# A change to a kernel

A Trainium2 kernel in raw Bass. Each change is traced through the code before it is run; then its result is given, and at the end why.

## The inputs

From the reference program:

~~~python
D_MODEL = 1024
BATCH = 1
SEQ = 256
DEPTH = 2
DEC_BATCH = 8
DEC_SEQ = 4
PAST_LEN = 1024
PAGE_SIZE = 128
N_A_LAYERS = DEPTH // 2
N_B_LAYERS = DEPTH - N_A_LAYERS
EPS = 1e-6
NEG = -1e30
CHUNK = 128
D_AV = 2 * D_MODEL
A_GROUPS = 8
A_GROUP_DIM = D_AV // A_GROUPS
HEAD_DIM = 64
WINDOWS = (128, 512, 2048)
DILATIONS = (1, 4, 16)
N_GROUPS_B = len(WINDOWS)
HPG = 4
N_HEADS_B = N_GROUPS_B * HPG
ATT_W = N_HEADS_B * HEAD_DIM
PEER_HEADS = 8
N_KEYS = 128
N_EXPERTS = N_KEYS * N_KEYS
D_QUERY = 256
D_HALF = D_QUERY // 2
PEER_TOPK = 16
PEER_BLOCK = 256
kernel_name = "yoco_gmlp_dilated_peer_step"
_drawn_inputs = setup_inputs
def setup_inputs(seed: int = 0) -> dict:
    key = jax.random.key(seed)
    ks = jax.random.split(key, 24)
    f32 = jnp.float32
    def nrm(k, shape, scale):
        return jax.random.normal(k, shape, f32) * scale
    def gain(k, shape):
        return 1.0 + 0.05 * jax.random.normal(k, shape, f32)
    lens = [min(w, PAST_LEN) for w in WINDOWS]
    return {
        'x_prompt': nrm(ks[0], (BATCH, SEQ, D_MODEL), 1.0),
        'x_sample': nrm(ks[1], (DEC_BATCH, DEC_SEQ, D_MODEL), 1.0),
        'cache_kv_w128': nrm(ks[2], (DEC_BATCH, lens[0], 2, HPG, HEAD_DIM), 1.0),
        'cache_kv_w512': nrm(ks[3], (DEC_BATCH, lens[1], 2, HPG, HEAD_DIM), 1.0),
        'cache_kv_w2048': nrm(ks[4], (DEC_BATCH, lens[2], 2, HPG, HEAD_DIM), 1.0),
        'a_norm': gain(ks[5], (N_A_LAYERS, D_MODEL)),
        'a_w_in': nrm(ks[6], (N_A_LAYERS, D_MODEL, 2 * D_AV), D_MODEL ** -0.5),
        'a_v_norm': gain(ks[7], (N_A_LAYERS, D_AV)),
        'a_w_s': nrm(ks[8], (N_A_LAYERS, A_GROUPS, CHUNK, CHUNK), 0.5 * CHUNK ** -0.5),
        'a_b_s': 1.0 + 0.1 * jax.random.normal(ks[9], (N_A_LAYERS, A_GROUPS, CHUNK), f32),
        'a_w_out': nrm(ks[10], (N_A_LAYERS, D_AV, D_MODEL), D_AV ** -0.5),
        'kv_norm': gain(ks[11], (D_MODEL,)),
        'w_kv': nrm(ks[12], (D_MODEL, 2 * ATT_W), D_MODEL ** -0.5),
        'b_norm': gain(ks[13], (N_B_LAYERS, D_MODEL)),
        'b_w_q': nrm(ks[14], (N_B_LAYERS, D_MODEL, ATT_W), D_MODEL ** -0.5),
        'b_w_o': nrm(ks[15], (N_B_LAYERS, ATT_W, D_MODEL), ATT_W ** -0.5),
        'ffn_norm': gain(ks[16], (DEPTH, D_MODEL)),
        'peer_w_q': nrm(ks[17], (DEPTH, D_MODEL, PEER_HEADS * D_QUERY), D_MODEL ** -0.5),
        'peer_sub_keys': nrm(ks[18], (DEPTH, 2, N_KEYS, D_HALF), D_HALF ** -0.5),
        'peer_u': nrm(ks[19], (DEPTH, N_EXPERTS, D_MODEL), D_MODEL ** -0.5),
        'peer_v': nrm(ks[20], (DEPTH, N_EXPERTS, D_MODEL), PEER_HEADS ** -0.5),
        'final_norm': gain(ks[21], (D_MODEL,)),
    }
def setup_inputs(seed=0):
    import zlib
    import numpy as np
    out = dict(_drawn_inputs(seed))
    spreads = {}
    factors = {'b_norm': 3.868}
    for name, (base, spread) in spreads.items():
        noise = np.random.default_rng([zlib.crc32(name.encode()), seed]).standard_normal(out[name].shape)
        drawn = base * np.exp(spread * noise) if base else spread * noise
        out[name] = __import__('jax').numpy.asarray(drawn.astype(out[name].dtype))
    for name, factor in factors.items():
        out[name] = (out[name] * factor).astype(out[name].dtype)
    return out
~~~

## The kernel

This version passes the check below. Parts that the changes do not touch are left out, as marked.

~~~python
from contextlib import ExitStack
import numpy as np
import concourse.bass as bass
from concourse import mybir
F32 = mybir.dt.float32
F16 = mybir.dt.float16
F32R = mybir.dt.float32r
U32 = mybir.dt.uint32
ACT = mybir.ActivationFunctionType
ALU = mybir.AluOpType
AXX = mybir.AxisListType.X
P = 128
D = 1024
DC = D // P
NPROMPT, NB, NS = 256, 8, 4
NSAMP = NB * NS
T = NPROMPT + NSAMP
TILES = [(0, 128), (128, 128), (256, 32)]
EPS = 1e-6
DAV = 2 * D
FC = DAV // P
AG = 8
# ... lines 23 to 26 left out
NK = 128
NQ = 4
EQ = NK // NQ
GT = 8
# ... lines 31 to 33 left out
WINDOWS_OF_GATES = [(0, 15), (3, 15), (0, 15), (0, 15)]
# ... lines 35 to 39 left out
NG, HPG, HD = 3, 4, 64
# ... lines 41 to 48 left out
CS = [1, 4, 4]
COFF = [0, 256, 1280]
KV = 2304
SCOLS = sum(CK) + NG * NSAMP
BLK = 2048
R = 4
HBLK = BLK // 2
# ... lines 56 to 61 stand in the diff
          ("up", 3, None, (2, [], {h: [h] for h in range(8)})), ("down", 2, 3, None),
          ("down", 3, None, (3, [0, 1, 2], {0: [3], 1: [4, 5], 2: [6], 3: [7]}))]
BIG = -3.0e38
TO_ACT = [("v", 12), ("u", FC), ("s0", 9), ("U0", NK), ("qn", 2), ("k", AC), ("vn", 9), ("sp", 2), ("pp", 20),
          ("s1", 9), ("U1", NK)]
TO_DVE = [("gate", FC), ("wo", DC), ("q0", HP), ("e0", 3), ("V0", NQ * DC),
          ("qb", AC), ("qk", 48), ("sc", 3), ("ps", 24), ("ob", DC), ("q1", HP), ("e1", 3),
          ("V1", NQ * DC)]
MEAN_BANK = {1: 7, 2: 3, 3: 3, 4: 3, 5: 7}
def due(done, of, q):
    first, last = WINDOWS_OF_GATES[q]
    return min(GR, max(0, (16 * done - first * of) * GR // ((last - first) * of)))
def gated_after(q):
    out = {h: [] for h in range(EQ + 1)}
    for it in range(2):
# ... lines 77 to 83 left out
    at, out = 0, {}
# ... lines 85 to 88 left out
def build(nc, i, o):
    A0, D0 = starts(TO_ACT), starts(TO_DVE)
    with ExitStack() as ctx:
        def sem(name):
            return ctx.enter_context(nc.semaphore(name))
        cursor = {"at": (nc.sbuf_base + 31) // 32 * 32}
        def at_address(name, at, shape, dt=F32):
            return nc.alloc_sbuf_tensor_at(name, shape, dt, offset=at)
# ... lines 97 to 102 left out
        ring, ring_at = place("ring", [P, R, BLK])
        w_lo = at_address("w_lo", ring_at, [P, 2 * R, HBLK], F32R)
        wide, wide_at = place("wide", [P, 16 * T])
# ... lines 106 to 111 left out
        eh_hi = at_address("eh_hi", early_at, [P, DC, T], F32R)
        eh_lo = at_address("eh_lo", early_at + 4 * DC * T, [P, DC, T], F32R)
        ew_hi = at_address("ew_hi", early_at + 8 * DC * T, [P, HI_SLOTS, HBLK], F32R)
        C_lo = at_address("C_lo", big_at, [P, 2, EQ, T], F32R)
        stat, _ = place("stat", [P, 16])
# ... lines 117 to 125 left out
        hots, hots_at = place("hots", [P, 1664])
        work = at_address("work", hots_at, [P, 5632])
        C_hi, shared_at = place("C_hi", [P, EQ, T], F32R)
        cursor["at"] = hots_at + 4 * 5632
        hT, _ = place("hT", [P, DC, T])
        rs, _ = place("rs", [P, 3, T])
        slots, slots_at = place("slots", [P, 3, T])
        q_lo = at_address("q_lo", slots_at, [NSAMP, AW], F32R)
        skT, _ = place("skT", [P, 2, 2, NK])
        sbias, _ = place("sbias", [P, SCOLS])
        q_hi, _ = place("q_hi", [NSAMP, AW], F32R)
        cursor["at"] = max(cursor["at"], shared_at + 4 * EQ * T)
        assert cursor["at"] <= nc.sbuf_usable_end
        ps = ctx.enter_context(nc.psum_tensor("ps", [P, 8, 512], F32))
        def view(t, at, *shape, parts=P):
            n = int(np.prod(shape))
            v = t[0:parts, at:at + n]
            if len(shape) == 1:
                return v
            names = "abcd"[:len(shape)]
# ... lines 146 to 151 stand in the diff
        bss = view(big, DAV + AG * P, AG, NSAMP)
        wsp = view(big, 3328, AG, P)
        wss = view(big, 4352, AG, NSAMP)
        maskp = view(big, 4608, P)
        masks = view(big, 4736, NSAMP)
        iota = view(big, 15872, P)
        qT = view(wide, 0, HP, T)
        S2 = view(mid, 0, 2, HP * NK)
        Ssam = view(mid, 2 * HP * NK, 2 * SH, NK)
        S = view(big, EQ * T, HP, NK)
        cand = view(big, EQ * T + 2048, PH, TOP * TOP)
        eq = view(big, EQ * T + 4096, PH * TOP, TOP)
# ... lines 164 to 177 left out
        C = view(big, 0, 2, EQ, T)
# ... lines 179 to 196 left out
        gained_in_wide = squares_in_wide
        root_cols = warm[:, 5:8]
        hv = at_address("hv", hots_at, [P, DC, 2 * T], F32R)
        qn = slots[0:NSAMP].rearrange("p a b -> p (a b)")[:, 0:AW]
        landed = [sem(f"landed{r}") for r in range(R)]
        blocks_begun = sem("blocks_begun")
        x_loaded = [sem(f"x_loaded{k}") for k in range(NX)]
        consts_loaded, mix_loaded = sem("consts_loaded"), sem("mix_loaded")
        act_full, act_free = sem("act_full"), sem("act_free")
        dve_full, dve_free = sem("dve_full"), sem("dve_free")
        ones_set = sem("ones_set")
        x_ready = sem("x_ready")
# ... lines 209 to 214 stand in the diff
        hi_made, lo_made = sem("hi_made"), sem("lo_made")
        halves_begun = sem("halves_begun")
        ehi_made, elo_made, ehalves_begun = sem("ehi_made"), sem("elo_made"), sem("ehalves_begun")
        eh_hi_made, eh_lo_made = sem("eh_hi_made"), sem("eh_lo_made")
        h_hi_made, h_lo_made = sem("h_hi_made"), sem("h_lo_made")
        C_hi_made, C_lo_made = sem("C_hi_made"), sem("C_lo_made")
        sub_keys_loaded, sbias_loaded = sem("sub_keys_loaded"), sem("sbias_loaded")
        v_square, v_ready, ws_ready, ug_ready = sem("v_square"), sem("v_ready"), sem("ws_ready"), sem("ug_ready")
        exp_in, exp_out = sem("exp_in"), sem("exp_out")
        slot_ready = sem("slot_ready")
        hot_ready = sem("hot_ready")
        gate_full, gate_free = sem("gate_full"), sem("gate_free")
        dstep = sem("dstep")
        q_parts = sem("q_parts")
        samples_full, samples_moved = sem("samples_full"), sem("samples_moved")
        samples_turned, samples_out = sem("samples_turned"), sem("samples_out")
        masks_cleared = sem("masks_cleared")
        vc_loaded, dist_loaded = sem("vc_loaded"), sem("dist_loaded")
        k_landed = [sem(f"k_landed{b}") for b in range(NB)]
        k_used = sem("k_used")
        sm_in, sm_exp, sm_out = sem("sm_in"), sem("sm_exp"), sem("sm_out")
        pp_in, pp_exp, pp_out = sem("pp_in"), sem("pp_exp"), sem("pp_out")
        moved = sem("moved")
        av_saved, kv_saved, out_done = sem("av_saved"), sem("kv_saved"), sem("out_done")
        block = ctx.enter_context(nc.Block())
        @block.sync
        def _(sp):
# ... lines 242 to 245 left out
            for name in ("w_in_v", "w_in_u", "w_out", "peer_q0", "U0", "V0", "w_q", "w_k", "w_v",
# ... lines 247 to 250 left out
                if name.startswith("U"):
# ... lines 252 to 258 left out
                    for s, b0 in order:
                        with sp.Fori(0, per // R) as it:
                            for r in range(R):
                                sp.wait_ge(blocks_begun, it * R + (n + r - R + 2))
                                sp.dma_start(ring[:, r, :], s[it * R + (b0 + r)]).then_inc(landed[r], 16)
                        n += per
                    continue
                for b in range(src.shape[0]):
                    if n >= R:
                        sp.wait_ge(blocks_begun, n - R + 2)
                    sp.dma_start(ring[:, n % R, :], src[b]).then_inc(landed[n % R], 16)
                    n += 1
        @block.gpsimd
        def _(pool):
# ... lines 273 to 280 left out
            pool.dma_start(wsp, i["wsp"]).then_inc(mix_loaded, 16)
            pool.dma_start(wss[0:NSAMP], i["wss"]).then_inc(mix_loaded, 16)
            pool.dma_start(maskp, i["maskp"]).then_inc(mix_loaded, 16)
            pool.dma_start(masks[0:NSAMP], i["masks"]).then_inc(mix_loaded, 16)
            pool.wait_ge(v_ready, 1)
            pool.dma_start(o["a_v_prompt"], v[:, 1, :]).then_inc(av_saved, 16)
            pool.dma_start(o["a_v_sample"], v[0:NSAMP, 2, :]).then_inc(av_saved, 16)
# ... lines 288 to 300 left out
            pool.wait_ge(dve_free, D0["qb"] + AC)
# ... lines 302 to 305 left out
            pool.wait_ge(act_free, A0["sp"])
            pool.dma_start(o["kT"], ak).then_inc(kv_saved, 16)
            pool.dma_start(o["v_prompt"], av[:, 0:2, :]).then_inc(kv_saved, 16)
            pool.dma_start(o["v_sample"], av[0:NSAMP, 2, :]).then_inc(kv_saved, 16)
            for c in (0, DC // 2):
                pool.wait_ge(h_ready, 4 * DC + c + DC // 2)
                pool.dma_start(o["yT"][:, c:c + DC // 2, :], hT[:, c:c + DC // 2, :]).then_inc(out_done, 16)
# ... lines 313 to 316 left out
        def _(pe):
            state = {"block": 0, "half": 0}
            def arrived(n, i4=None, rounds=0):
                want = 16 * (n // R + 1)
                pe.wait_ge(landed[n % R], want if i4 is None else i4 * (16 * rounds) + want)
                return n % R
            def act_bank(stage, k):
                if k < 4:
                    if A0[stage] > 0:
                        pe.wait_ge(act_free, A0[stage])
                else:
                    pe.wait_ge(act_free, A0[stage] + k - 3)
                return k % 4
            def dve_bank(stage, k):
                if k < 4:
                    if D0[stage] > 0:
                        pe.wait_ge(dve_free, D0[stage])
                else:
                    pe.wait_ge(dve_free, D0[stage] + k - 3)
                return 4 + k % 4
            def mean_square(nth):
                if nth < 5:
                    pe.wait_ge(squares_added, nth)
                    pe.matmul(ps[:, MEAN_BANK[nth], 0:T], ones[:], rs[:, 1, :], start=True, stop=True).then_inc(mean_full, 1)
                    return
                src = hT
                for c in range(DC):
# ... lines 344 to 379 stand in the diff
                        pe.wait_ge(elo_made, e0 + h + 1 if it is None else it * 8 + (e0 + h + 1))
                        pe.wait_ge(dve_free, d0 + h - 3 if it is None else it * 8 + (d0 + h - 3))
                        for c in range(DC):
                            if it is None and h == 0:
                                pe.wait_ge(eh_lo_made, (layer + 1) * DC + c + 1)
                            at = slice(c * P, (c + 1) * P)
                            out = ps[:, 4 + h % 4, 0:T]
                            one = pe.matmul(out, ew_hi[:, h % HI_SLOTS, at], eh_hi[:, c, :], start=(c == 0), stop=False)
                            two = pe.matmul(out, ew_hi[:, h % HI_SLOTS, at], eh_lo[:, c, :], start=False, stop=False)
                            three = pe.matmul(out, w_lo[:, h % (2 * R), at], eh_hi[:, c, :],
                                              start=False, stop=(c == DC - 1))
                            if c == 0:
                                if h % 2 == 0:
                                    one.then_inc(blocks_begun, 1)
                                two.then_inc(ehalves_begun, 1)
                            if c == DC - 1:
                                three.then_inc(dve_full, 1)
                        if it is None and h == 1:
                            mean_square(2 + 2 * layer)
                eight(None)
                with pe.Fori(1, 2) as it:
# ... lines 401 to 408 left out
            for fg in range(4):
                if fg >= 2:
                    pe.wait_ge(act_free, 3 * (fg - 1))
                for hf in range(4):
                    n = 4 * fg + hf
                    pe.wait_ge(elo_made, n + 1)
                    for m, (t0, tn) in enumerate(TILES):
                        out = ps[0:tn, 3 * (fg % 2) + m, :]
                        for cc in range(2):
# ... lines 418 to 420 left out
                            at = slice(cc * 512, (cc + 1) * 512)
                            one = pe.matmul(out, value_weights(c, m, False), ew_hi[:, n % HI_SLOTS, at],
                                            start=(c == 0), stop=False)
                            two = pe.matmul(out, value_weights(c, m, False), w_lo[:, n % (2 * R), at],
                                            start=False, stop=False)
                            last = pe.matmul(out, value_weights(c, m, True), ew_hi[:, n % HI_SLOTS, at],
                                             start=False, stop=(c == DC - 1))
                            if m == 0 and cc == 0:
                                if n % 2 == 0:
                                    one.then_inc(blocks_begun, 1)
                                two.then_inc(ehalves_begun, 1)
                        if hf == 3:
                            last.then_inc(act_full, 1)
                    if n == 1:
                        mean_square(1)
                    if n == 3:
                        pe.wait_ge(root_made, 1)
                        for mm, (tt, tnn) in enumerate(TILES):
# ... lines 439 to 464 stand in the diff
                project_queries(layer)
                pe.wait_ge(dve_free, D0[f"q{layer}"] + HP)
                pe.wait_ge(sub_keys_loaded, 16 * (layer + 1))
                for m, (t0, tn) in enumerate(TILES):
                    for g4 in range(4):
                        if m < 2 or g4 == 0:
                            b = act_bank(f"s{layer}", 4 * m + g4)
                        rows = slice(0, P) if m < 2 else slice(32 * g4, 32 * g4 + tn)
                        for j in range(4):
                            hp = 4 * g4 + j
                            last = pe.matmul(ps[rows, b, j * NK:(j + 1) * NK], qT[:, hp, t0:t0 + tn],
                                             skT[:, layer, hp % 2, :], start=True, stop=True)
                        if m < 2 or g4 == 3:
                            last.then_inc(act_full, 1)
                def slot_transposes():
                    for m in range(3):
                        pe.wait_ge(slot_ready, layer + 1)
                        b = dve_bank(f"e{layer}", m)
# ... lines 483 to 490 left out
                        last.then_inc(dve_full, 1)
# ... lines 492 to 503 left out
                def up_whole(q):
                    n0 = state["block"]
                    k0 = A0[f"U{layer}"] + q * EQ
                    pe.wait_ge(act_free, A0[f"U{layer}"])
                    with pe.Fori(0, 2) as it:
                        for bl in range(8):
                            r = arrived(n0 + bl, it, 2)
                            for j in range(2 * bl, 2 * bl + 2):
                                pe.wait_ge(act_free, it * 16 + (k0 + j - 3))
                                for c in range(DC):
# ... lines 514 to 516 left out
                                    if c == 0 and j % 2 == 0:
                                        last.then_inc(blocks_begun, 1)
                                last.then_inc(act_full, 1)
                    state["block"] += EQ // 2
                def product(out, h, tile, hi, lo, start, stop):
                    at = slice(tile * P, (tile + 1) * P)
                    one = pe.matmul(out, w_hi[:, h % HI_SLOTS, at], hi, start=start, stop=False)
                    two = pe.matmul(out, w_hi[:, h % HI_SLOTS, at], lo, start=False, stop=False)
                    if tile == 0:
                        if h % 2 == 0:
                            one.then_inc(blocks_begun, 1)
                        two.then_inc(halves_begun, 1)
# ... lines 529 to 692 left out
            def sample_products():
                for half in range(2):
                    for g in range(NG):
                        dst = sample_place(half, g)
# ... lines 697 to 706 left out
            pe.wait_ge(act_free, A0["pp"])
# ... lines 708 to 715 left out
            def unit_bank(kk):
                if kk >= 2:
                    pe.wait_ge(act_free, A0["pp"] + kk - 1)
                return kk % 2
            kk = 0
            for u in range(8):
# ... lines 722 to 727 left out
                for half in range(m + 1):
# ... lines 729 to 732 left out
                    last.then_inc(act_full, 1)
# ... lines 734 to 745 left out
                pe.wait_ge(act_free, A0["pp"] + kk)
# ... lines 747 to 754 left out
                last.then_inc(act_full, 1)
            pe.wait_ge(act_free, A0["s1"])
            pe.wait_ge(samples_out, 1)
            for c in range(DC):
                b = dve_bank("ob", c)
                for f in range(AC):
                    k = c * AC + f
                    if k % 16 == 0:
                        r = arrived(state["block"])
                    last = pe.matmul(ps[:, b, 0:T], ring[:, r, (k % 16) * P:(k % 16 + 1) * P], hT[:, f, :],
                                     start=(f == 0), stop=(f == AC - 1))
                    if k % 16 == 0:
                        last.then_inc(blocks_begun, 1)
                        state["block"] += 1
# ... lines 769 to 775 stand in the diff
        def _(act):
            def full(stage, k):
                act.wait_ge(act_full, A0[stage] + k + 1)
                return k % 4
            def norm_part(nth, e0=None):
                if nth > 1:
                    act.wait_ge(x_ready, nth - 1)
                for k in range(NX):
                    if nth == 1:
                        act.wait_ge(x_loaded[k], 16)
                    piece = slice(k * DC // NX, (k + 1) * DC // NX)
                    dst = squares_in_wide if nth <= 2 else hT
                    act.activation(dst[:, piece, :], xT[:, piece, :], ACT.Square).then_inc(squares, 1)
                if e0 is not None:
                    early_upper(e0, HI_LEAD)
                act.activation(warm[:, nth - 1:nth], ones[:, 0:1], ACT.Sqrt)
                act.wait_ge(ms_ready, nth if nth == 1 else nth + 1)
                act.activation(rs[:, 1, :], rs[:, 0, :], ACT.Sqrt).then_inc(root_ready, 1)
            def early_upper(e0, k):
                bl = early_block[e0 // 16] + k // 2
                act.wait_ge(landed[bl % R], 16 * (bl // R + 1))
                if e0 + k >= HI_SLOTS:
# ... lines 798 to 809 stand in the diff
            act.wait_ge(ones_set, 1)
            for c in range(DC):
                act.wait_ge(gained, c + 1)
                act.activation(hv[:, c, 0:T], hT[:, c, :], ACT.Copy).then_inc(hv_hi_made, 1)
            for k in range(HI_LEAD):
                early_upper(0, k)
            norm_part(1, 0)
            for k in range(16):
                fg, hf = k // 4, k % 4
                if k:
                    early_upper((k + HI_LEAD) // 16 * 16, (k + HI_LEAD) % 16)
                if 6 <= k < 6 + DC:
                    early_h(k - 6)
                if hf == 3:
                    if fg == 0:
                        act.wait_ge(cols_ready, 1)
                    if fg == 3:
                        early_upper(16, HI_LEAD)
                    for m, (t0, tn) in enumerate(TILES):
                        act.wait_ge(act_full, 3 * fg + m + 1)
                        act.activation(v[0:tn, m, fg * 512:(fg + 1) * 512], ps[0:tn, 3 * (fg % 2) + m, :],
                                       ACT.Gelu_apprx_tanh, scale=root_cols[0:tn, m:m + 1]).then_inc(act_free, 1)
            act.wait_ge(act_free, A0["u"])
            act.wait_ge(moved, 1)
            for m, (t0, tn) in enumerate(TILES):
# ... lines 835 to 848 stand in the diff
                        early_upper(e0, c - 4)
                norm_part(2 + 2 * layer, e0)
                for k in range(HI_LEAD + 1, 16):
                    early_upper(e0, k)
                block0 = first_split_block[layer]
                def upper_part(k, it=None, per=16):
                    n = layer * SPLIT + k
                    bl = block0 + k // 2
                    want = 16 * (bl // R + 1)
                    act.wait_ge(landed[bl % R], want if it is None else it * (2 * per) + want)
                    if n >= HI_SLOTS or it is not None:
                        begun = n - HI_SLOTS + 2
                        act.wait_ge(halves_begun, begun if it is None else it * per + begun)
                    act.activation(w_hi[:, k % HI_SLOTS, :], ring[:, bl % R, (k % 2) * HBLK:(k % 2 + 1) * HBLK],
                                   ACT.Copy).then_inc(hi_made, 1)
                def gates_applied(q):
                    act.wait_ge(gate_free, (layer * NQ + q + 1) * NGG + CREDIT)
                    if q:
                        act.wait_ge(dve_full, D0[f"V{layer}"] + q * DC)
                def upper_C(q, pieces):
                    for e0, e1 in pieces:
                        act.activation(C_hi[:, e0:e1, :], C[:, q % 2, e0:e1, :], ACT.Copy).then_inc(C_hi_made, 1)
                def up(nth, q, split=None):
                    k0 = nth * EQ + HI_LEAD
                    u0 = A0[f"U{layer}"] + q * EQ
                    def step(h, it=None):
                        upper_part(k0 + h, it, 8)
                        act.wait_ge(act_full, u0 + h + 1 if it is None else it * 8 + (u0 + h + 1))
                        e = h if it is None else it * 8 + h
                        act.activation(C[:, q % 2, e, :], ps[:, h % 4, 0:T], ACT.Gelu_apprx_tanh).then_inc(act_free, 1)
# ... lines 879 to 906 left out
                for m in range(2):
                    for g4 in range(4):
                        b = full(f"s{layer}", 4 * m + g4)
                        act.activation(S2[:, m, g4 * 512:(g4 + 1) * 512], ps[:, b, :], ACT.Copy).then_inc(act_free, 1)
                b = full(f"s{layer}", 8)
                act.activation(Ssam.rearrange("p a b -> p (a b)"), ps[:, b, :], ACT.Copy).then_inc(act_free, 1)
                act.wait_ge(h_ready, (1 + 2 * layer) * DC + DC)
                act.activation(h_hi[:], hT[:], ACT.Copy).then_inc(h_hi_made, 1)
                k0 = A0[f"U{layer}"]
                with act.Fori(0, EQ // 8) as it:
                    for j in range(8):
                        act.wait_ge(act_full, it * 8 + (k0 + j + 1))
# ... lines 919 to 957 left out
            for g in range(NG):
                n = CK[g]
                turned = ps[0:n, b, g * P:(g + 1) * P].rearrange("p (h b t) -> p b t h", h=4, b=NB)
                if g == 0:
                    dst = PsM0.rearrange("p b (h t) -> p b t h", h=4)
                else:
                    dst = PsM[0:n, g - 1].rearrange("p b (s h t) -> p b s h t", s=NS, h=4)[:, :, :, :, 0]
# ... lines 965 to 973 left out
            for u in range(8):
# ... lines 975 to 984 left out
                dst = hT[row:row + HD, :, m * P:(m + 1) * P]
# ... lines 986 to 1011 left out
        def _(dve):
# ... lines 1013 to 1016 left out
            def last_step():
                it = count["it"]
                dve.wait_ge(dstep, count["n"] if it is None else it * count["per"] + count["n"])
# ... lines 1020 to 1029 left out
            def full(stage, k):
                dve.wait_ge(dve_full, D0[stage] + k + 1)
# ... lines 1032 to 1036 left out
            def early_lower(e0, k):
                dve.wait_ge(ehi_made, e0 + k + 1)
                dve.tensor_tensor(w_lo[:, k % (2 * R), :], ring[:, k // 2 % R, k % 2 * HBLK:(k % 2 + 1) * HBLK],
                                  ew_hi[:, k % HI_SLOTS, :], ALU.subtract).then_inc(elo_made, 1)
            def norm(nth, e0=None):
# ... lines 1042 to 1047 left out
                if e0 is not None:
                    early_lower(e0, HI_LEAD)
                dve.wait_ge(mean_full, nth)
                dve.tensor_scalar(rs[:, 0, :], ps[:, MEAN_BANK[nth], 0:T], 1.0 / D, EPS, ALU.mult, ALU.add).then_inc(ms_ready, 1)
                dve.wait_ge(root_ready, nth if nth == 1 else nth + 1)
                link(dve.reciprocal(rs[:, 2, :], rs[:, 1, :]))
                if e0 is not None:
                    early_lower(e0, HI_LEAD + 1)
                newton(rs[:, 2, :], rs[:, 0, :], rs[:, 1, :])
            def early_lower_h(before, c, src=hT):
                dve.wait_ge(eh_hi_made, before + c + 1)
                dve.tensor_tensor(eh_lo[:, c, :], src[:, c, :], eh_hi[:, c, :], ALU.subtract).then_inc(eh_lo_made, 1)
            def scaled_chunk(gain, c, out=hT):
                dve.scalar_tensor_tensor(out=out[:, c, :], in0=xT[:, c, :], scalar=gains[:, gain, c:c + 1],
                                         in1=rs[:, 2, :], op0=ALU.mult, op1=ALU.mult).then_inc(h_ready, 1)
            def gained_chunk(gain, c, out):
# ... lines 1064 to 1069 stand in the diff
                        early_lower_h(before, c - 1, out)
                    dve.wait_ge(dve_free, D0[stage] + c + 1)
                    gained_chunk(gain, c, out)
                    if DC - 1 - HI_LEAD <= c < DC - 1:
                        early_lower(e0, c - (DC - 1 - HI_LEAD))
                dve.engine_nop().then_inc(x_ready, 1)
                early_lower_h(before, DC - 1, out)
            dve.memset(stat[:], 1.0).then_inc(moved, 1)
            dve.engine_nop().then_inc(gate_free, CREDIT)
            dve.wait_ge(consts_loaded, 16 * 3)
            def value_low(c):
                dve.wait_ge(hv_hi_made, c + 1)
                dve.tensor_tensor(hv[:, c, T + NSAMP:2 * T], hT[:, c, 0:NPROMPT], hv[:, c, 0:NPROMPT], ALU.subtract)
                dve.tensor_tensor(hv[:, c, T:T + NSAMP], hT[:, c, NPROMPT:T], hv[:, c, NPROMPT:T],
                                  ALU.subtract).then_inc(hv_lo_made, 1)
            for c in range(DC):
                if c % (DC // NX) == 0:
                    dve.wait_ge(x_loaded[c * NX // DC], 16)
                gained_chunk(0, c, hT)
# ... lines 1089 to 1092 left out
            for k in range(HI_LEAD):
                early_lower(0, k)
# ... lines 1095 to 1100 left out
            dve.tensor_copy(root_cols[0:NSAMP, 2:3], ps[0:NSAMP, 6, 2 * P:2 * P + 1]).then_inc(cols_ready, 1)
# ... lines 1102 to 1110 left out
            dve.tensor_tensor(wsp, wsp, maskp.unsqueeze(1).broadcast_to((P, AG, P)), ALU.mult)
            dve.tensor_tensor(wss[0:NSAMP], wss[0:NSAMP],
                              masks[0:NSAMP].unsqueeze(1).broadcast_to((NSAMP, AG, NSAMP)), ALU.mult).then_inc(ws_ready, 1)
            for k in range(HI_LEAD + 1):
                early_lower(16, k)
            dve.wait_ge(v_square, 1)
            dve.tensor_scalar(stat[:, 3:6], stat[:, 0:3], 1.0 / DAV, EPS, ALU.mult, ALU.add).then_inc(ms_ready, 1)
            early_lower(16, HI_LEAD + 1)
            dve.wait_ge(root_ready, 2)
            link(dve.reciprocal(stat[:, 9:12], stat[:, 6:9]))
            newton(stat[:, 9:12], stat[:, 3:6], stat[:, 12:15])
            for m, (t0, tn) in enumerate(TILES):
                last = dve.scalar_tensor_tensor(out=v[0:tn, m, :], in0=v[0:tn, m, :], scalar=stat[0:tn, 9 + m:10 + m],
                                                in1=vgain[0:tn], op0=ALU.mult, op1=ALU.mult)
# ... lines 1125 to 1136 stand in the diff
                link(dve.tensor_tensor(ps[:, b, NPROMPT:T], ps[:, b, NPROMPT:T], bss[:, g, :], ALU.add))
# ... lines 1138 to 1146 stand in the diff
                    dve.tensor_tensor(qT[:, c, :], ps[:, b, 0:T], rs[:, 2, :], ALU.mult).then_inc(dve_free, 1)
                    if 1 <= c < 16 - HI_LEAD - 1:
                        early_lower(e0, HI_LEAD + 1 + c)
                    if 4 <= c < 4 + DC:
                        scaled_chunk(1 if layer == 0 else 4, c - 4)
                def take_wait():
                    dve.memset(stat[:, 15:16], 0.0)
# ... lines 1154 to 1198 left out
                dve.wait_ge(act_free, A0[f"U{layer}"])
                route(2, Ssam, SH)
                dve.wait_ge(h_hi_made, layer + 1)
                dve.tensor_tensor(h_lo[:], hT[:], h_hi[:], ALU.subtract).then_inc(h_lo_made, 1)
# ... lines 1203 to 1252 left out
                def apply_gates(q, j):
                    dve.wait_ge(gate_full, (layer * NQ + q) * NGG + j + 1)
                    dst = C[:, q % 2, :, j * GT:(j + 1) * GT]
# ... lines 1256 to 1260 left out
                def lower_C(q, chunks):
                    for k in chunks:
                        e0, e1 = CCHUNKS[k]
# ... lines 1264 to 1306 left out
            dve.wait_ge(act_free, A0["k"])
            dve.tensor_tensor(q_lo[:], qn, q_hi[:], ALU.subtract).then_inc(q_parts, 1)
            dve.memset(work[:, 3968:3968 + 1024], 0.0).then_inc(masks_cleared, 1)
            dve.memset(mid[0:NSAMP, 5376:5376 + 768], 0.0).then_inc(masks_cleared, 1)
            for b_ in range(NB):
                dve.wait_ge(k_landed[b_], 16 * NG)
                for g in range(NG):
# ... lines 1314 to 1324 left out
                    dve.wait_ge(dve_free, D0["qk"] + (b_ * NG + g) * 2 + 2)
# ... lines 1326 to 1340 left out
            dve.wait_ge(dve_free, D0["ps"])
            link(dve.reduce_max(stat[:, 9:10], Ss, AXX))
            dve.tensor_scalar(stat[:, 9:10], stat[:, 9:10], -1.0, None, ALU.mult).then_inc(sm_in, 1)
            dve.wait_ge(sm_exp, 1)
            link(dve.reciprocal(stat[:, 10:11], stat[:, 10:11]))
            dve.tensor_scalar(Ss, Ss, stat[:, 10:11], None, ALU.mult).then_inc(sm_out, 1)
            dve.wait_ge(dist_loaded, 16)
            def unit_scores(u):
                h, m = u // 2, u % 2
                n = P * (m + 1)
                if u >= 2:
                    dve.wait_ge(act_free, A0["pp"] + sum(3 if w % 2 else 2 for w in range(u - 1)))
# ... lines 1353 to 1357 left out
                dve.wait_ge(dve_free, D0["ps"] + 3 * u + 3)
                top = stat[:, 11 + 2 * m:12 + 2 * m]
# ... lines 1360 to 1362 left out
            for u in range(8):
                m = u % 2
                n = P * (m + 1)
                if u + 1 < 8:
                    unit_scores(u + 1)
                total = stat[:, 12 + 2 * m:13 + 2 * m]
                dve.wait_ge(pp_exp, u + 1)
# ... lines 1370 to 1376 stand in the diff
                scaled_chunk(5, c)
def _lhs_blocks(w):
    m = w.shape[1] // 256
    return w.reshape(8, 128, m, 2, 128).transpose(2, 1, 3, 0, 4).reshape(m, 128, 2048)
def _constants():
    r = np.arange(128)
    out = {"ident": np.eye(128), "iota": np.tile(r, (128, 1)), "maskp": r[:, None] <= r[None, :]}
# ... lines 1384 to 1386 left out
    for g, (w, d) in enumerate(zip(WINDOWS, DILS)):
# ... lines 1388 to 1407 left out
def _layout(a):
# ... lines 1409 to 1419 left out
    i["wss"] = np.tile(ws[:, :4, :4].transpose(2, 0, 1), (8, 1, 8))
# ... lines 1421 to 1457 left out
~~~

## The check

Each version is built for the chip and then run in the instruction-level simulator with its race detector on. The run must end, and the outputs must be finite and agree with the reference within bounds. A version can fail by a data race, a semaphore race, a deadlock, NaN or inf, wrong values, a read of memory that it has not written, or a refusal by the build. The simulator fills memory that was never written with NaN and refuses most reads of bytes that still belong to an earlier tile. The race detector takes semaphore waits and drains, with what follows from them, as order. Queue order serves between TensorE's matmuls and transposes, except in the row-tile case below; on another engine it does not order a compute instruction's write after an earlier compute instruction's read, whatever the distance. It also counts as data races, when nothing orders them, two engines on one PSUM bank and 32-partition quadrant, reads included; two matmuls from different row tiles of one tiling mode into one bank and quadrant; and two Pool instructions in which different Q7 cores both read or both write the same 16 partitions, the cores being counted from each operand's start partition. A wait on an engine's compute instruction covers its earlier compute instructions. Most reads of SBUF or PSUM bytes last written under another tensor's name are refused, padding included.

## Change 1, to the kernel above

~~~diff
--- before.py
+++ after.py
@@ -56,6 +56,7 @@
 HI_SLOTS = 4
 HI_LEAD, LO_LEAD = 3, 2
 SPLIT = 7 * EQ
+GATE_LAG = 7
 CCHUNKS = [(0, 1), (1, 3), (3, 6), (6, 10), (10, 14), (14, 19), (19, 25), (25, 32)]
 STAGES = [("up", 1, 0, None), ("down", 0, 1, (0, [0, 1, 2], {0: [3], 1: [4, 5], 2: [6], 3: [7]})),
           ("up", 2, None, (1, [], {h: [h] for h in range(8)})), ("down", 1, 2, None),
@@ -146,6 +147,8 @@
             return v.rearrange(f"p ({' '.join(names)}) -> p {' '.join(names)}",
                                **{c: s for c, s in zip(names, shape)})
         uT = view(wide, 0, FC, T)
+        ug_hi = at_address("ug_hi", hots_at, [P, FC, T], F32R)
+        ug_lo = at_address("ug_lo", wide_at, [P, FC, T], F32R)
         v = view(mid, 0, 3, DAV)
         vgain = view(big, 0, DAV)
         bsp = view(big, DAV, AG, P)
@@ -209,6 +212,7 @@
         squares = sem("squares")
         ms_ready, root_ready = sem("ms_ready"), sem("root_ready")
         h_ready, gained = sem("h_ready"), sem("gained")
+        ug_hi_made, ug_lo_made = sem("ug_hi_made"), sem("ug_lo_made")
         hv_hi_made, hv_lo_made = sem("hv_hi_made"), sem("hv_lo_made")
         mean_full, squares_added = sem("mean_full"), sem("squares_added")
         root_made, root_turned, cols_ready = sem("root_made"), sem("root_turned"), sem("cols_ready")
@@ -344,36 +348,43 @@
                     pe.wait_ge(squares, (nth - 1) * NX + c * NX // DC + 1)
                     last = pe.matmul(ps[:, MEAN_BANK[nth], 0:T], ones[:], src[:, c, :], start=(c == 0), stop=(c == DC - 1))
                 last.then_inc(mean_full, 1)
-            def project_split(stage, e0, fresh):
-                def eight(it):
-                    for h in range(8):
-                        pe.wait_ge(elo_made, e0 + h + 1 if it is None else it * 8 + (e0 + h + 1))
-                        if it is None and h < 4:
-                            pe.wait_ge(act_free, A0[stage] - 3 if h < 3 else A0[stage] - 2)
-                        else:
-                            free = A0[stage] + h - 3
-                            pe.wait_ge(act_free, free if it is None else it * 8 + free)
-                        for c in range(DC):
-                            if it is None and h == 0:
-                                pe.wait_ge(eh_lo_made, fresh + c + 1)
-                            at = slice(c * P, (c + 1) * P)
-                            out = ps[:, h % 4, 0:T]
-                            one = pe.matmul(out, ew_hi[:, h % HI_SLOTS, at], eh_hi[:, c, :], start=(c == 0), stop=False)
-                            two = pe.matmul(out, ew_hi[:, h % HI_SLOTS, at], eh_lo[:, c, :], start=False, stop=False)
-                            three = pe.matmul(out, w_lo[:, h % (2 * R), at], eh_hi[:, c, :],
-                                              start=False, stop=(c == DC - 1))
-                            if c == 0:
-                                if h % 2 == 0:
-                                    one.then_inc(blocks_begun, 1)
-                                two.then_inc(ehalves_begun, 1)
-                            if c == DC - 1:
-                                three.then_inc(act_full, 1)
-                eight(None)
-                with pe.Fori(1, 2) as it:
-                    eight(it)
+            def mixer_gate(c):
+                b = dve_bank("gate", c)
+                g = c * P // 256
+                for m, (t0, tn) in enumerate(TILES):
+                    w = wsp[:, g, :] if m < 2 else wss[0:NSAMP, g, :]
+                    last = pe.matmul(ps[:, b, t0:t0 + tn], v[0:tn, m, c * P:(c + 1) * P], w, start=True, stop=True)
+                last.then_inc(dve_full, 1)
+            def mixer_u():
+                for h in range(16):
+                    pe.wait_ge(elo_made, 16 + h + 1)
+                    if h < 4:
+                        pe.wait_ge(act_free, A0["u"] - 3 if h < 3 else A0["u"] - 2)
+                    else:
+                        pe.wait_ge(act_free, A0["u"] + h - 3)
+                    for c in range(DC):
+                        if h == 0:
+                            pe.wait_ge(eh_lo_made, c + 1)
+                        at = slice(c * P, (c + 1) * P)
+                        out = ps[:, h % 4, 0:T]
+                        one = pe.matmul(out, ew_hi[:, h % HI_SLOTS, at], eh_hi[:, c, :], start=(c == 0), stop=False)
+                        two = pe.matmul(out, ew_hi[:, h % HI_SLOTS, at], eh_lo[:, c, :], start=False, stop=False)
+                        three = pe.matmul(out, w_lo[:, h % (2 * R), at], eh_hi[:, c, :],
+                                          start=False, stop=(c == DC - 1))
+                        if c == 0:
+                            if h % 2 == 0:
+                                one.then_inc(blocks_begun, 1)
+                            two.then_inc(ehalves_begun, 1)
+                    three.then_inc(act_full, 1)
+                    if h == GATE_LAG:
+                        pe.wait_ge(v_ready, 1)
+                        pe.wait_ge(ws_ready, 1)
+                        pe.wait_ge(act_free, A0["u"])
+                    if h >= GATE_LAG:
+                        mixer_gate(h - GATE_LAG)
                 state["block"] += 8
             def project_queries(layer):
-                e0, d0 = 16 * (layer + 2), D0[f"q{layer}"]
+                e0, d0 = 16 * (layer + 3), D0[f"q{layer}"]
                 pe.wait_ge(act_free, A0[f"s{layer}"])
                 def eight(it):
                     for h in range(8):
@@ -439,26 +450,26 @@
                             last = pe.transpose(ps[0:tnn, 6, mm * P:(mm + 1) * P], rs[:, 2, tt:tt + tnn], ident[:])
                         last.then_inc(root_turned, 1)
             state["block"] += 8
-            project_split("u", 16, 0)
-            pe.wait_ge(v_ready, 1)
-            pe.wait_ge(ws_ready, 1)
-            for c in range(FC):
-                b = dve_bank("gate", c)
-                g = c * P // 256
-                for m, (t0, tn) in enumerate(TILES):
-                    w = wsp[:, g, :] if m < 2 else wss[0:NSAMP, g, :]
-                    last = pe.matmul(ps[:, b, t0:t0 + tn], v[0:tn, m, c * P:(c + 1) * P], w, start=True, stop=True)
-                last.then_inc(dve_full, 1)
+            mixer_u()
+            for c in range(16 - GATE_LAG, FC):
+                mixer_gate(c)
             for c in range(DC):
-                r = arrived(state["block"])
                 b = dve_bank("wo", c)
-                for f in range(FC):
-                    if c == 0:
-                        pe.wait_ge(ug_ready, f + 1)
-                    last = pe.matmul(ps[:, b, 0:T], ring[:, r, f * P:(f + 1) * P], uT[:, f, :],
-                                     start=(f == 0), stop=(f == FC - 1))
-                    if f == 0:
-                        last.then_inc(blocks_begun, 1)
+                for n in range(2 * c, 2 * c + 2):
+                    pe.wait_ge(elo_made, 32 + n + 1)
+                    for k in range(8):
+                        f = n % 2 * 8 + k
+                        if c == 0:
+                            pe.wait_ge(ug_lo_made, f + 1)
+                        at = slice(k * P, (k + 1) * P)
+                        out = ps[:, b, 0:T]
+                        one = pe.matmul(out, ew_hi[:, n % HI_SLOTS, at], ug_hi[:, f, :], start=(f == 0), stop=False)
+                        two = pe.matmul(out, ew_hi[:, n % HI_SLOTS, at], ug_lo[:, f, :], start=False, stop=False)
+                        last = pe.matmul(out, w_lo[:, n % (2 * R), at], ug_hi[:, f, :], start=False, stop=(f == FC - 1))
+                        if k == 0:
+                            if n % 2 == 0:
+                                one.then_inc(blocks_begun, 1)
+                            two.then_inc(ehalves_begun, 1)
                 last.then_inc(dve_full, 1)
                 state["block"] += 1
             def peer(layer):
@@ -769,7 +780,7 @@
                 last.then_inc(dve_full, 1)
             peer(1)
             mean_square(5)
-        early_block = [0, 8, 8 + 8 + DC, 8 + 8 + DC + 8 + 8 * EQ // 2 + 12]
+        early_block = [0, 8, 8 + 8, 8 + 8 + DC, 8 + 8 + DC + 8 + 8 * EQ // 2 + 12]
         first_split_block = [8 + 8 + DC + 8 + EQ // 2]
         first_split_block.append(first_split_block[0] + SPLIT // 2 + 3 + 3 + 3 + 3 + 8 + EQ // 2)
         @block.scalar
@@ -798,12 +809,6 @@
                     act.wait_ge(ehalves_begun, e0 + k - HI_SLOTS + 2)
                 act.activation(ew_hi[:, k % HI_SLOTS, :], ring[:, bl % R, (k % 2) * HBLK:(k % 2 + 1) * HBLK],
                                ACT.Copy).then_inc(ehi_made, 1)
-            def early_outputs(stage, e0, dst, function, first=0, last=16):
-                for c in range(first, last):
-                    if HI_LEAD < c + HI_LEAD < 16:
-                        early_upper(e0, c + HI_LEAD)
-                    act.wait_ge(act_full, A0[stage] + c + 1)
-                    act.activation(dst[:, c, :], ps[:, c % 4, 0:T], function).then_inc(act_free, 1)
             def early_h(c):
                 act.wait_ge(h_ready, c + 1)
                 act.activation(eh_hi[:, c, :], hT[:, c, :], ACT.Copy).then_inc(eh_hi_made, 1)
@@ -835,14 +840,29 @@
                 junk = work[0:tn, m * DAV:(m + 1) * DAV] if m < 2 else view(big, 16384, DAV, parts=tn)
                 last = act.activation(junk, v[0:tn, m, :], ACT.Square, accum_out=stat[0:tn, m:m + 1])
             last.then_inc(v_square, 1)
-            early_outputs("u", 16, uT, ACT.Gelu_apprx_tanh, 0, 2)
-            act.wait_ge(ms_ready, 2)
-            act.activation(stat[:, 6:9], stat[:, 3:6], ACT.Sqrt).then_inc(root_ready, 1)
-            early_outputs("u", 16, uT, ACT.Gelu_apprx_tanh, 2)
+            def gated_high(c):
+                act.wait_ge(ug_ready, c + 1)
+                act.activation(ug_hi[:, c, :], uT[:, c, :], ACT.Copy).then_inc(ug_hi_made, 1)
+            for c in range(FC):
+                if c == 2:
+                    act.wait_ge(ms_ready, 2)
+                    act.activation(stat[:, 6:9], stat[:, 3:6], ACT.Sqrt).then_inc(root_ready, 1)
+                if c:
+                    early_upper((16 + c + HI_LEAD) // 16 * 16, (c + HI_LEAD) % 16)
+                act.wait_ge(act_full, A0["u"] + c + 1)
+                act.activation(uT[:, c, :], ps[:, c % 4, 0:T], ACT.Gelu_apprx_tanh).then_inc(act_free, 1)
+                if c > GATE_LAG:
+                    gated_high(c - GATE_LAG - 1)
+            for c in range(FC - GATE_LAG - 1, FC):
+                gated_high(c)
+            early_upper(32, HI_LEAD)
             def peer(layer):
-                e0 = 16 * (layer + 2)
+                e0 = 16 * (layer + 3)
                 src = hT if layer == 0 else gained_in_wide
                 for c in range(DC):
+                    if layer == 0:
+                        for k in range(4 + 2 * c, min(6 + 2 * c, 16)):
+                            early_upper(32, k)
                     act.wait_ge(gained, (1 + 2 * layer) * DC + c + 1)
                     act.activation(eh_hi[:, c, :], src[:, c, :], ACT.Copy).then_inc(eh_hi_made, 1)
                     if 4 <= c < 4 + HI_LEAD:
@@ -1064,6 +1084,9 @@
                 dve.tensor_scalar(out[:, c, :], xT[:, c, :], gains[:, gain, c:c + 1], None, ALU.mult).then_inc(gained, 1)
             def add_chunks(stage, gain, before, out, e0):
                 for c in range(DC):
+                    if stage == "wo":
+                        for k in range(4 + 2 * c, min(6 + 2 * c, 16)):
+                            early_lower(32, k)
                     b = full(stage, c)
                     dve.tensor_tensor(xT[:, c, :], xT[:, c, :], ps[:, b, 0:T], ALU.add).then_inc(dve_free, 1)
                     if c:
@@ -1125,12 +1148,10 @@
                 if m == 2:
                     last.then_inc(v_ready, 1)
                 early_lower(16, HI_LEAD + 2 + m)
-            for k in range(HI_LEAD + 5, 16):
-                early_lower(16, k)
-            dve.wait_ge(act_free, A0["s0"])
-            for c in range(FC):
+            def gated(c):
                 b = full("gate", c)
                 g = c * P // 256
+                dve.wait_ge(act_free, A0["u"] + c + 1)
                 dve.tensor_tensor(ps[:, b, 0:NPROMPT].rearrange("p (m t) -> p m t", m=2),
                                   ps[:, b, 0:NPROMPT].rearrange("p (m t) -> p m t", m=2),
                                   bsp[:, g:g + 1, :].broadcast_to((P, 2, P)), ALU.add)
@@ -1138,9 +1159,24 @@
                 dve.tensor_tensor(uT[:, c, :], uT[:, c, :], ps[:, b, 0:T], ALU.mult).then_inc(dve_free, 1)
                 dve.wait_ge(dve_free, D0["gate"] + c + 1)
                 dve.engine_nop().then_inc(ug_ready, 1)
-            add_chunks("wo", 1, DC, hT, 32)
+            def gated_low(c):
+                dve.wait_ge(ug_hi_made, c + 1)
+                dve.tensor_tensor(ug_lo[:, c, :], uT[:, c, :], ug_hi[:, c, :], ALU.subtract).then_inc(ug_lo_made, 1)
+            for k in range(HI_LEAD + 5, 16):
+                early_lower(16, k)
+                gated(k - HI_LEAD - 5)
+            for c in range(16 - HI_LEAD - 5, FC):
+                early = c - (16 - HI_LEAD - 5)
+                if early < HI_LEAD:
+                    early_lower(32, early)
+                gated(c)
+                gated_low(early)
+            for c in range(8, FC):
+                gated_low(c)
+            early_lower(32, HI_LEAD)
+            add_chunks("wo", 1, DC, hT, 48)
             def peer(layer):
-                e0 = 16 * (layer + 2)
+                e0 = 16 * (layer + 3)
                 norm(2 + 2 * layer, e0)
                 for c in range(HP):
                     b = full(f"q{layer}", c)
@@ -1370,7 +1406,7 @@
                 link(dve.reciprocal(total, total))
                 dve.tensor_scalar(Pps[m][:, :, 0:n], Pps[m][:, :, 0:n], total, None, ALU.mult).then_inc(pp_out, 1)
             dve.wait_ge(kv_saved, 16 * 3)
-            add_chunks("ob", 4, 2 * DC, gained_in_wide, 48)
+            add_chunks("ob", 4, 2 * DC, gained_in_wide, 64)
             peer(1)
             norm(5)
             for c in range(DC):
~~~

### Trace

1. Hunks in order.
- `GATE_LAG = 7` is new.
- `ug_hi` is placed at `hots_at` and `ug_lo` at `wide_at`, each [128, 16, 288] F32R.
- Semaphores `ug_hi_made` and `ug_lo_made` are new.
- PE: `project_split` becomes `mixer_gate` (banks 4..7) and `mixer_u` (banks 0..3). The queries use e0 = 48 and 64.
- PE: `wo` becomes a three-product split over 16 halves, waiting on `elo_made` 33..48.
- `early_block` gains an entry 16.
- ACT: `early_outputs` becomes an inline loop with `gated_high`, and the peer loop for layer 0 adds uppers 4..15 of e0 = 32.
- DVE: `add_chunks` adds lowers 4..15 for `wo`. `gated` and `gated_low` are new, and e0 moves to 48 and 64.

2. Placement. `ug_hi` takes 16*288*4 = 18432 bytes from `hots_at`, and `hT` lies past `hots_at + 22528`, so it is untouched. `hv` and the `work` junk share those bytes. `gated_high(0)` waits for `ug_ready` 1, which follows `v_ready`, which follows `v_square`. By then the value matmuls and the squares are finished, so this is ordered.

3. Does the in-place `ug_lo` over `uT` break a reader or a name? `gated_low(c)` waits `ug_hi_made` c+1, so ACT's read of `uT[:, c]` is over. Its own product was completed by the `dve_free` wait in `gated`. PE waits `ug_lo_made` f+1 and reads under the name `ug_lo`. Each chunk is written at identical addresses, element on element. Closed.

4. PSUM. In `mixer_u`, h = 0..2 wait `act_free` 9, h = 3 waits 10 and h = 4 waits 13. The gates at h = 7 wait `v_ready`, `ws_ready` and `act_free` 12, which frees banks 4 and 5. Banks 6 and 7 were read by DVE before `v_ready`. `mixer_gate(4)` at h = 11 waits `dve_free` 1, and `wo` c = 0 waits 16. No bank meets two engines.

5. Deadlock in the u phase. PE at h = 7 needs lower 7 and `v_ready`. ACT reaches upper 7 at c = 4, waiting `ehalves_begun` 21, the start of h = 4. DVE then does lower 8 and `gated(0)`, while PE issues gate 0 after h = 7. ACT c = 8 does upper 11 (waits 25, h = 8 begun) and `gated_high(0)`, which is available. At c = 13 upper (32, 0) waits 30, h = 13 begun, which needs lower 13. That lower follows `gated(4)`, whose gate came at h = 11. At c = 15 upper (32, 2) waits 32, h = 15 begun. No cycle.

6. Weights of `wo`. Half n of block n//2 holds tiles f = 8*(n%2)+k, matching the old `ring[:, r, f*P...]`. Stream block 16 + n//2 sits in ring slot (n//2)%4, which is `w_lo[:, n % 8]`. SP refills on `blocks_begun` n-2, and the increment at even n follows the preceding half. Consistent.

7. After the u phase, ACT does upper (32, 3) at `ehalves_begun` 33, the start of n = 0. DVE finishes `gated_low` 0..15 and lower (32, 3). `elo_made` is then 36. This progresses.

8. `add_chunks("wo", ...)` and ACT's peer loop, first trip c = 0. Uppers 4 and 5 wait 34 and 35 (n = 1, 2 begun), and lowers 4 and 5 wait `ehi_made` 37 and 38. Middle trip c = 3: uppers 10 and 11 wait n = 7 and n = 8 begun, where n = 8 needs lower 8 from DVE's c = 2. Counts match positions.

9. Do the counts stay in position when the next stage starts? The kept lines say `if 4 <= c < 4 + HI_LEAD:` then `early_upper(e0, c - 4)`, with e0 = 48. So ACT c = 4 runs uppers (32, 12), (32, 13), then (48, 0). Only at c = 5 do (32, 14) and (32, 15) come. `ehi_made` goes 46, then 47 for (48, 0), 48 for (32, 14), 49 for (32, 15).

10. DVE likewise: `if DC - 1 - HI_LEAD <= c < DC - 1:` gives c = 4, 5, 6. At c = 4 DVE does lowers 12 and 13, then lower (48, 0), which waits `ehi_made` 49. ACT can reach 49: upper 15 waits only n = 12 begun, and upper (48, 0) only n = 13 begun. The DVE side therefore does see uppers 14 and 15 before reading them. That half of the suspicion closes on the wait for 49.

11. The PE side does not close. Lower (48, 0) writes `w_lo[:, 0]` and raises `elo_made` from 46 to 47. PE at n = 14 executes `pe.wait_ge(elo_made, 32 + n + 1)`, which is 47, so that increment releases it. Lower (32, 14), which writes `w_lo[:, 6, :]`, is issued only at the top of DVE's c = 5. PE's third product at n = 14 reads `w_lo[:, 6, ...]` with no order against that write.

12. Does another wait order them? At c = 7 the bank wait is `dve_free` 16+7-3 = 20, DVE's c = 3. The `ug_lo_made` waits are only at c = 0. Nothing else stands before the read. At n = 15 the wait for 48 is met by lower (32, 14), while lower (32, 15) still writes `w_lo[:, 7, :]`: the same race again.

13. What the bytes hold: before lower 14 they are the raw `ring` block written by DMA, so an early read would also meet another tensor's name, or give wrong sums. Which of these shows depends on timing. The missing order does not.

14. The query stage for layer 0 waits 49 and up, by which time the totals have caught up. Layer 1 uses e0 = 64 with no interleaved uppers, and block 172 is in slot 0, so it stays aligned.

15. Weighing: space, banks, names and deadlock close. The interleaving of e0 = 48 before halves 14 and 15 of `wo` breaks the `elo_made` count. PE's read of `w_lo` slot 6 against DVE's write is unordered on every schedule. A refused read of `ring` bytes is possible only on some timings and ranks second. The forecast is a data race.

Verdict before the run: it fails with a data race (chance of passing: 5 in 100).

### Result

The version read memory that it had not written, or went out of bounds.

~~~text
RuntimeError: Attempt to read data for sbuf tensor w_lo_51 (id: 8) accessed memory that's potentially conflicting with
  - ring_50 (line 97, 
~~~

## Trying a fix

Steps 9 to 13 found this. `w_lo_51` (id 8) is PE's third product at n = 14, 15; `ring_50` is the block still unconverted there; line 97 belongs to `ring_50`, where the message is cut. Both ACT and DVE must finish e0 = 32 before starting 48.

~~~diff
--- before.py
+++ after.py
@@ -866,6 +866,6 @@
                     act.wait_ge(gained, (1 + 2 * layer) * DC + c + 1)
                     act.activation(eh_hi[:, c, :], src[:, c, :], ACT.Copy).then_inc(eh_hi_made, 1)
-                    if 4 <= c < 4 + HI_LEAD:
-                        early_upper(e0, c - 4)
+                    if DC - HI_LEAD <= c:
+                        early_upper(e0, c - (DC - HI_LEAD))
                 norm_part(2 + 2 * layer, e0)
                 for k in range(HI_LEAD + 1, 16):
@@ -1094,6 +1094,6 @@
                     dve.wait_ge(dve_free, D0[stage] + c + 1)
                     gained_chunk(gain, c, out)
-                    if DC - 1 - HI_LEAD <= c < DC - 1:
-                        early_lower(e0, c - (DC - 1 - HI_LEAD))
+                    if DC - HI_LEAD <= c:
+                        early_lower(e0, c - (DC - HI_LEAD))
                 dve.engine_nop().then_inc(x_ready, 1)
                 early_lower_h(before, DC - 1, out)
~~~

The next stage's parts 0 to 2 move to c = 5, 6, 7 on both engines, after parts 14 and 15 of e0 = 32 at the top of c = 5. The counts 47 and 48 then belong to their own halves. The new waits need wo halves 13 to 15 begun, which no longer depend on them, so no deadlock should arise. Layer 1 only shifts by one trip. Left-out lines and a hidden race remain the risk. Chance of passing: 87 in 100.

The patched version passed the check.

The pass fits the cause but does not show which half was read early. `w_lo_51` is a tensor's name, not PE's third product; that this product at n = 14 or 15 made the read is inferred from the counts. It cures the fault in layer 0 and keeps the split, the interleaved gates and the three-part lead. "Both ACT and DVE must finish" is too strong: PE waits of 48 at n = 14 and 49 at n = 15 would do. Layer 1 shifts needlessly. Neither hunk was run alone or on a chip.

## Why change 1 failed

The check refuses most reads of bytes last written under another tensor's name. `w_lo` overlays `ring`, so PE may read a slot only after its lower. Before the change `wo` used `ring` directly, and each split stage finished its sixteen lowers before the next stage's lead, so the nth `elo_made` belonged to the nth lower.

A chip can be harmed too: nothing orders the pair, and an early read multiplies whole weights instead of residuals.

The trace in hindsight. Steps 9 to 12 reached the cause and their counts hold. The wrong step is 15, and step 13 prepared it. Step 13 offered "or give wrong sums" beside the refusal, though under this check an early read of those bytes is refused and gives no sums. Step 15 placed the refused read second because it is "possible only on some timings", which is true but does not rank it below a race, so the forecast became a data race. It was assumed, unchecked, that the race detector would speak before the memory check.

The printed check lists the refused read as its own failure. Lower 14 stands in DVE's order after the instruction whose increment frees n = 14, and lower 15 after the one that frees n = 15, so each of the two reads competes with a write that its wait does not cover. Durations were never estimated; whether PE arrives first does depend on them. The pass of the patched version shows no second fault behind this one.

To carry over. When a stage joins a stream counted by one semaphore, list the increments in program order, including lead-in work kept for the next stage, and check that the count each wait names is reached only once the item it guards is finished. If the bytes read early were last written under another tensor's name, count the refused read as a likely outcome of its own beside the race.
